# A change to a kernel

A Trainium2 kernel in raw Bass. Each change is traced through the code before it is run; then its result is given, and at the end why.

## The inputs

From the reference program:

~~~python
D_MODEL = 1024
BATCH = 1
SEQ = 256
DEPTH = 1
GDN_HEADS = 8
GDN_DK = 128
GDN_DV = 128
GDN_CONV = 4
CHUNK = 64
SC_WIDTH = D_MODEL
SC_CONV = 3
D_FF_RAW = (8 * D_MODEL + 2) // 3
D_FF = (D_FF_RAW + 255) // 256 * 256
EPS = 1e-6
N_MOD = 6
QK_W = GDN_HEADS * GDN_DK
V_W = GDN_HEADS * GDN_DV
QKV_W = 2 * QK_W + V_W
Q_OFF = 0
K_OFF = Q_OFF + QK_W
V_OFF = K_OFF + QK_W
Z_OFF = V_OFF + V_W
A_OFF = Z_OFF + V_W
BETA_OFF = A_OFF + GDN_HEADS
SCB_OFF = BETA_OFF + GDN_HEADS
SCC_OFF = SCB_OFF + SC_WIDTH
SCX_OFF = SCC_OFF + SC_WIDTH
GA_OFF = SCX_OFF + SC_WIDTH
GB_OFF = GA_OFF + D_MODEL
IN_COLS = GB_OFF + D_MODEL
DEPTH_2 = 2
N_MIXERS = 2
N_GLA = (DEPTH_2 + 1) // 2
N_MLA = DEPTH_2 // 2
GLA_HEADS = 4
GLA_DK = D_MODEL // 2 // GLA_HEADS
GLA_DV = D_MODEL // GLA_HEADS
GLA_GATE_RANK = 16
GLA_TAU = 16.0
GLA_CHUNK = 64
MLA_HEADS = 8
MLA_NOPE = 128
MLA_ROPE = 64
MLA_VDIM = 128
MLA_Q_RANK = 384
MLA_KV_RANK = 256
ROPE_THETA = 10000.0
Q_BLOCK = 128
def setup_inputs(seed=0):
    out = dict(first_inputs(seed))
    for name, value in second_inputs(seed + 1).items():
        if name != "x":
            out[name + "_2"] = value
    return out
def setup_inputs(seed=0):
    import zlib
    import numpy as np
    out = dict(_drawn_inputs(seed))
    spreads = {}
    factors = {'norm1_w': 5.473,
     'gdn_norm_w': 8.0,
     'norm2_w': 8.0,
     'norm_mix_2': 2.739,
     'norm_ffn_2': 3.241,
     'gla_g_out_2': 5.718,
     'mla_g_q_2': 8.0,
     'mla_g_kv_2': 8.0,
     'final_norm_2': 2.864}
    for name, (base, spread) in spreads.items():
        noise = np.random.default_rng([zlib.crc32(name.encode()), seed]).standard_normal(out[name].shape)
        drawn = base * np.exp(spread * noise) if base else spread * noise
        out[name] = jnp.asarray(drawn.astype(out[name].dtype))
    for name, factor in factors.items():
        out[name] = (out[name] * factor).astype(out[name].dtype)
    return out
~~~

## The kernel

This version passes the check below. Parts that the changes do not touch are left out, as marked.

~~~python
from contextlib import ExitStack
import numpy as np
import concourse.bass as bass
from concourse import mybir
F32 = mybir.dt.float32
F32R = mybir.dt.float32r
I32 = mybir.dt.int32
ALU = mybir.AluOpType
ACT = mybir.ActivationFunctionType
AX_X = mybir.AxisListType.X
P = 128
EPS = 1e-6
LOG_EXP = "natural_log_exp_and_others"
CHUNK = 64
# ... lines 15 to 17 left out
        self.ctx, self.nc, self.made = ctx, nc, {}
# ... lines 19 to 22 left out
class Stream:
    slots_filled = {}
    slot_user = {}
    blocks = 0
    def __init__(self, n, per, first, wide=1):
        cls = Stream
        self.n, self.per, self.wide = n, per, wide
        self.slots = [first + j * wide for j in range(per)] if isinstance(first, int) else first
        self.block0 = cls.blocks
        self.fill0, self.free = [], []
        for j, s in enumerate(self.slots):
            spans = range(s, s + wide)
            self.free.append(max(cls.slot_user.get(x, 0) for x in spans))
            self.fill0.append(cls.slots_filled.get(s, 0))
            cls.slots_filled[s] = self.fill0[-1] + n
            for x in spans:
                cls.slot_user[x] = self.block0 + (n - 1) * per + j + 1
        cls.blocks += n * per
        self.end = cls.blocks
    def landed(self, i, j):
        return 16 * self.fill0[j] + 16 * i + 16
    def done(self, i, j):
        return self.block0 + i * self.per + j + 1
class SplitStream:
    SLOTS = 4
    RINGS = 3 * SLOTS
    pieces = 0
    last_piece = {}
    def __init__(self, n, per, slots=SLOTS):
        self.n, self.per, self.slots = n, per, slots
        self.block0, self.piece0 = Stream.blocks, SplitStream.pieces
# ... lines 54 to 58 left out
        self.end = Stream.blocks
        self.free = [Stream.slot_user.get(s, 0) for s in range(slots)]
# ... lines 61 to 68 left out
    def done(self, i, j):
        return self.block0 + i * self.per + j + 1
    def piece(self, i, j):
        return self.piece0 + i * self.per + j + 1
def program(nc, a, out):
    x, c1, c2, pos = a["x"], a["c"], a["c_2"], a["positions_2"]
    SEQ, D = x.shape[1:]
    KB = D // P
    NT = SEQ // P
    NCH = SEQ // CHUNK
    H1 = a["gdn_a_log"].shape[1]
    W_QKV = a["gdn_conv_w"].shape[2]
    TAPS1, TAPS2 = a["gdn_conv_w"].shape[1], a["sc_conv_w"].shape[1]
    DFF = a["w_ffn_out"].shape[1]
    FB = DFF // P
# ... lines 84 to 93 left out
    NOPE, ROPE = 128, 64
# ... lines 95 to 97 left out
    ADA = 512
    T = SEQ
    ctx = ExitStack()
    with ctx:
# ... lines 102 to 119 stand in the diff
        hT = sb("hT", [P, KB, T])
        with nc.sbuf_tensor("big", [P, 4 * KB, T], F32) as big:
# ... lines 122 to 128 stand in the diff
        halves = sb("halves", [P, LEVELS, P])
# ... lines 130 to 133 left out
        vec_cols = sb("vec_cols", [P, 92])
        n1_cols = sb("n1_cols", [P, KB])
        conv_cols = sb("conv_cols", [P, TAPS1 * W_QKV // P])
        mod = sb("mod", [P, 160])
# ... lines 138 to 146 stand in the diff
        head_rows = sb("head_rows", [P, 2, H1])
        xtok = big[:, 0:KB, :].rearrange("p b t -> p (b t)").rearrange("p (n d) -> p n d", n=NT)
        sq = big[:, 3 * KB:4 * KB, :]
        def rows(ap, n):
            return ap.rearrange("(r p) -> r p", p=P) if len(ap.shape) == 1 else ap.rearrange("a (r p) -> (a r) p", p=P)
        V_N2, V_NF, V_MIX, V_FFN2, V_FIN = 0, 8, 16, 32, 48
        V_SC, V_GN, V_GG, V_GQ, V_GKV, V_BG, V_END = 56, 80, 81, 83, 86, 88, 92
# ... lines 154 to 164 left out
        SCRATCH = 12162
        with nc.sbuf_tensor("scratch", [P, SCRATCH], F32) as scratch:
            pass
        act_parts = sb("act_parts", [P, FB, 2, T], F32R)
# ... lines 169 to 282 left out
        Stream.slots_filled, Stream.slot_user, Stream.blocks, SplitStream.pieces, SplitStream.last_piece = {}, {}, 0, 0, {}
        st_h1 = SplitStream(H1, 9, slots=3)
        st_p = SplitStream(1, 3 * KB, slots=3)
        PA, O1 = KB, 2 * KB
        for at in range(SplitStream.RINGS, 2 * HALF):
            Stream.slot_user[at] = st_p.end
        st_f1, st_d1 = SplitStream(FB // 2, 4), SplitStream(KB // 2, 8)
# ... lines 290 to 308 stand in the diff
        run1 = np.cumsum(SPREAD1)
# ... lines 310 to 317 left out
        LOW_OF = {0: 0, 1: 1, 3: 2, 4: 3, 6: 4}
        FFN_OF = {1: 0, 4: 1, 6: 2}
# ... lines 320 to 345 left out
        SUM_FFN3 = SUM_MLA + A_FFN3 - A_MLA
# ... lines 347 to 356 stand in the diff
        @block.sync
        def _(sp):
# ... lines 359 to 365 left out
            def load_ada(u, w=None, col=None, halves=(0, 1)):
                if w is None:
                    w, col = ada_source(u)
# ... lines 369 to 571 left out
        def _(pe):
# ... lines 573 to 600 left out
            def norm_sum(n, fs=range(KB)):
                for f in fs:
                    if f == 0:
                        pe.wait_ge(S("norm_free"), n + 1)
                    pe.wait_ge(S("norm_sq"), KB * n + f + 1)
                    mm = pe.matmul(bank[6][:, 0:T], ones[:, :], sq[:, f, :], start=f == 0, stop=f == KB - 1)
                    if f == KB - 1:
                        mm.then_inc(S("norm_sum"), 1)
            def split_product(st, i, j, acc, x_parts, ks, kb, ready=None, part=None):
                x_high, x_low = x_parts if isinstance(x_parts, tuple) else (x_parts[:, :, 0, :], x_parts[:, :, 1, :])
                hi, lo = (w[:, j % st.slots, :].rearrange("p (k n) -> p k n", n=P) for w in (w_high, w_low))
                for n, k in enumerate(ks):
                    if part is not None and k not in part:
                        continue
                    if n == 0:
# ... lines 616 to 643 stand in the diff
                        hidden(i)
                else:
                    for i in range(2):
                        hidden(i)
                    with pe.Fori(1, n_up) as p:
                        hidden(2 * p, p - 1)
                        hidden(2 * p + 1)
# ... lines 651 to 664 stand in the diff
                            ada_sum(mac + KB * 8 + 1)
                with pe.Fori(0, st_d.n - 1) as i:
# ... lines 667 to 846 left out
            for j in range(KB):
                pe.wait_ge(S("evacuated"), st_p.done(0, PA + j) + 3 - 2)
                split_product(st_p, 0, PA + j, bank[j % 2], h1_parts, IN_PARTS[0], KB, part=[H1 - 1] if j < 2 else None)
            for j in range(KB):
                if j == KB - 1:
# ... lines 852 to 858 stand in the diff
                ada_rows(A_GLA, KB, 0, h, first=True)
            norm_sum(3)
# ... lines 861 to 872 left out
            def head2(i, gemm, chain):
                at = [0]
# ... lines 875 to 963 left out
            pe.wait_ge(S("evacuated"), st_h2.block0 + 3)
            head2(0, True, False)
            for i in range(1, H2):
                head2(i, True, True)
# ... lines 968 to 978 stand in the diff
            wl = slot(LAT, KB, MLA_COLS)
# ... lines 980 to 1099 left out
            for j in range(KB):
                for k in range(H3 - 2):
                    out_part(st_o3, OUT3, j, k, big)
            turn_weights(last)
# ... lines 1104 to 1114 stand in the diff
                for g in range(KB // 4):
# ... lines 1116 to 1123 left out
        def _(act):
            def norm(n):
                act.wait_ge(S("norm_sum"), n + 1)
                act.wait_ge(S("h_scaled"), KB * n + 1)
                if n == 0:
# ... lines 1129 to 1135 stand in the diff
                    act.activation(dst[:, f, :], dst[:, f, :], ACT.Identity, bias=mod[:, col + f:col + f + 1])\
                       .then_inc(S("h_ready"), 1)
# ... lines 1138 to 1147 stand in the diff
            act.sem_inc(S("lat_sq"), 1)
            act.sem_inc(S("evacuated"), 3)
            act.sem_inc(S("norm_free"), 1)
# ... lines 1151 to 1297 left out
            head1(H1 - 1, True, last=True)
            head1(H1, False)
# ... lines 1300 to 1311 stand in the diff
                if j:
                    mix_high(j - 1)
                high(st_p, 0, PA + j + 3, IN_PARTS)
            mix_high(KB - 1)
# ... lines 1316 to 1349 stand in the diff
                def output(i, last=False):
                    for j in range(8):
                        if j % 4 == 3:
                            b = j // 4
                            act.wait_ge(S("d_added"), FFN_OF[n] * KB + 2 * i + b + 1)
                            act.wait_ge(S("gemm_done"), st_d.done(i, j))
                            if last and b:
# ... lines 1357 to 1363 stand in the diff
                            high(st_d, i + 1, j - 5, OUT_PARTS)
# ... lines 1365 to 1383 left out
            def copy_out2(i, j, last=False):
                first = isinstance(i, int) and i == 0
# ... lines 1386 to 1416 left out
            def head2(i, gemm, chain, last=False):
# ... lines 1418 to 1436 left out
                act.wait_ge(S("evacuated"), st_h2.done(i - 1, 1) + 3)
                act.activation(r, r, ACT.Silu).then_inc(S("expo_done"), 1)
                act.preload_act_table_set(LOG_EXP)
# ... lines 1440 to 1445 stand in the diff
                act.wait_ge(S("o2_sum"), n)
                act.activation(lnb[:, 0:T], bank[4][:, 0:T], ACT.Ln, bias=eps_col[:, 0:1], scale=1.0 / (DV2 * P)).then_inc(S("o2_rn"), 1)
                act.wait_ge(S("o2_rn"), 2 * n - 1)
                act.activation(lnb[:, T:2 * T], lnb[:, 0:T], ACT.Exp, scale=-0.5).then_inc(S("o2_rn"), 1)
            head2(0, True, False)
            decays(1)
            with act.Fori(1, H2 - 1) as i:
# ... lines 1453 to 1459 stand in the diff
            def latent_square(q, t):
                if q and t == NT - 1:
                    act.wait_ge(S("gemm_done"), st_lat.end)
# ... lines 1463 to 1491 left out
            act.sem_inc(S("evacuated"), 1)
# ... lines 1493 to 1526 left out
            def attended(i):
                act.wait_ge(S("o3_done"), i + 1)
                for e in range(2):
                    dst = big[:, 2 * i + e, :] if isinstance(i, int) else big[:, bass.ds(2 * i + e, 1), :]
# ... lines 1531 to 1540 left out
                copy_values(i + 1)
# ... lines 1542 to 1548 stand in the diff
                act.wait_ge(S("turned"), KB // 2 + m + 1)
                n, g = divmod(m, KB // 4)
                act.activation(xtok[:, n, g * 512:(g + 1) * 512], bank[m % 2][:, :], ACT.Copy).then_inc(S("y_copied"), 1)
        @block.vector
        def _(dve):
# ... lines 1554 to 1574 left out
            def unit_bias(u, sums, src=ADA_BANK[:, 0:4], n=1):
                dve.wait_ge(S("ada_sum"), sums)
                cols = bass.ds(4 * (u + MOD_UNIT), 4 * n)
                dve.tensor_tensor(mod[:, cols], src, bias_cols[:, cols], ALU.add).then_inc(S("mod_ready"), 1)
            def ada_bias(b, row, n, unit):
                dve.wait_ge(S("ada_sum"), b + 1)
                dst, bias = (w[:, 4 * unit:4 * unit + 4 * n].rearrange("p (r q) -> p q r", q=4) for w in (mod, bias_cols))
                sums = ADA_BANK[:, 0:64].rearrange("p (q r) -> p q r", q=4)[:, :, row:row + n]
                dve.tensor_tensor(dst, sums, bias, ALU.add).then_inc(S("mod_ready"), 1)
            def low(st, i, j, parts):
                m, s = len(parts[j % len(parts)]) * P, j % st.slots
# ... lines 1586 to 1598 stand in the diff
                dve.scalar_tensor_tensor(parts[:, f, 1, :], hT[:, f, :], mod[:, col:col + 1], parts[:, f, 0, :].bitcast(F32), ALU.add, ALU.subtract)\
# ... lines 1600 to 1614 stand in the diff
            low(st_h1, 0, 0, IN_PARTS)
            ada_bias(0, 0, len(early), 0)
# ... lines 1617 to 1623 stand in the diff
            for j in (1, 2):
                low(st_h1, 0, j, IN_PARTS)
# ... lines 1626 to 1856 left out
            def norm_cols(n):
# ... lines 1858 to 1863 stand in the diff
                        dve.tensor_tensor(xT[:, f, :], xT[:, f, :], evac[:, f % 4, :], ALU.add).then_inc(S("o_added"), 1)
                    else:
                        dve.wait_ge(S("gemm_done"), st_p.done(0, O1 + f))
                        dve.scalar_tensor_tensor(xT[:, f, :], bank[f % 2][:, 0:T], mod[:, 2 * KB + f:2 * KB + f + 1], xT[:, f, :], ALU.mult, ALU.add)\
                           .then_inc(S("o_added"), 1)
# ... lines 1869 to 1877 stand in the diff
                        if units and last and j == 6:
                            ada_bias(units.sums + units.lone, units.lone, 8 - units.lone, units.first + units.lone + MOD_UNIT)
                        if j % 4 == 3:
                            b = j // 4
                            f = slice(2 * i + b, 2 * i + b + 1) if last else bass.ds(2 * i + b, 1)
# ... lines 1883 to 1889 stand in the diff
                                dve.tensor_tensor(xT[:, f, :], xT[:, f, :], evac[:, b, :], ALU.add).then_inc(S("d_added"), 1)
                            dve.wait_ge(S("d_added"), first + 2 * i + b + 1)
                            if last and b:
                                dve.sem_inc(S("evacuated"), 4)
                            dve.tensor_tensor(sq[:, f, :], xT[:, f, :], xT[:, f, :], ALU.mult).then_inc(S("norm_sq"), 1)
# ... lines 1895 to 1900 left out
                        if units and last and j == 4:
                            ada_copy(units.sums + units.lone, units.accs + 2, "ada_rows")
# ... lines 1903 to 1909 stand in the diff
                        dve.tensor_tensor(xT[:, j, :], xT[:, j, :], evac[:, j % 4, :], ALU.add).then_inc(S("o_added"), 1)
                    else:
                        col = gate * KB + j
                        dve.wait_ge(S("gemm_done"), st.done(0, j))
                        dve.wait_ge(S("evacuated"), st.done(0, j - 1) + 3)
                        dve.scalar_tensor_tensor(xT[:, j, :], accs[j // 2][:, j % 2 * T:(j % 2 + 1) * T], mod[:, col:col + 1], xT[:, j, :],
                                                 ALU.mult, ALU.add).then_inc(S("o_added"), 1)
# ... lines 1917 to 1923 stand in the diff
                    self.first, self.up, self.down, self.c_first, self.mac, self.sums, self.accs = first, up, down, c_first, mac, sums, accs
                def some(self, n, ks, acc=None):
                    c0 = 0 if isinstance(n, int) and n < self.c_first else KB
                    if self.down:
                        if acc is None:
                            acc = acc4[:, n, :] if n < 4 else ada_acc[:, :]
# ... lines 1930 to 1937 left out
                    ada_unit(self.first + n, c0, self.mac + KB * n, ks, sums=self.sums + n)
# ... lines 1939 to 1954 stand in the diff
                        if q == 0:
                            low(st_f, i, 3, IN_PARTS)
                        elif not last:
# ... lines 1958 to 1970 stand in the diff
                            units.some(unit, [4 * half + 2 * q, 4 * half + 2 * q + 1])
# ... lines 1972 to 1985 stand in the diff
            low(st_h2, 0, 0, IN_PARTS)
            norm_scale(2, *norm_cols(2))
            norm_apply(2, xT)
            for f in range(KB):
                dve.wait_ge(S("norm_sq"), 3 * KB + f + 1)
                dve.tensor_scalar(xT[:, f, :], xT[:, f, :], mod[:, 6 * KB + f:6 * KB + f + 1], None, ALU.add).then_inc(S("h_ready"), 1)
# ... lines 1992 to 1998 stand in the diff
            for j in (1, 2, 3):
# ... lines 2000 to 2035 left out
            def head2(i, gemm=True, last=False):
# ... lines 2037 to 2082 left out
                if gemm and not last:
                    low(st_h2, i + 1, 0, IN_PARTS)
                    low(st_h2, i + 1, 1, IN_PARTS)
# ... lines 2086 to 2091 stand in the diff
                                             ALU.mult, ALU.mult).then_inc(S("o2_norm"), 1)
                dve.wait_ge(S("o2_norm"), 2 * n)
# ... lines 2094 to 2099 left out
            with dve.Fori(1, H2 - 1) as i:
# ... lines 2101 to 2107 stand in the diff
            for q in (0, 2):
                dve.tensor_scalar(neg3[:, q, :], causal_q[:, :], 1.0, 1e30, ALU.subtract, ALU.mult).then_inc(S("neg3"), 1)
# ... lines 2110 to 2138 left out
            def softmax(i):
# ... lines 2140 to 2147 left out
                for e in range(2):
# ... lines 2149 to 2151 left out
                    for t in range(NT):
                        cols = slice(t * P, 3 * P if t else P)
# ... lines 2154 to 2156 left out
            with dve.Fori(0, st_h3.n - 1) as i:
# ... lines 2158 to 2168 stand in the diff
    from concourse.bass_utils import run_bass_kernel_spmd
# ... lines 2170 to 2175 left out
    shape = arrays["in_x"].shape
# ... lines 2177 to 2180 left out
~~~

## The check

Each version is built for the chip and then run in the instruction-level simulator with its race detector on. The run must end, and the outputs must be finite and agree with the reference within bounds. A version can fail by a data race, a semaphore race, a deadlock, NaN or inf, wrong values, a read of memory that it has not written, or a refusal by the build. The simulator fills memory that was never written with NaN and refuses most reads of bytes that still belong to an earlier tile. The race detector takes semaphore waits and drains, with what follows from them, as order. Queue order serves between TensorE's matmuls and transposes, except in the row-tile case below; on another engine it does not order a compute instruction's write after an earlier compute instruction's read, whatever the distance. It also counts as data races, when nothing orders them, two engines on one PSUM bank and 32-partition quadrant, reads included; two matmuls from different row tiles of one tiling mode into one bank and quadrant; and two Pool instructions in which different Q7 cores both read or both write the same 16 partitions, the cores being counted from each operand's start partition. A wait on an engine's compute instruction covers its earlier compute instructions. Most reads of SBUF or PSUM bytes last written under another tensor's name are refused, padding included.

## Change 1, to the kernel above

~~~diff
--- before.py
+++ after.py
@@ -102,18 +102,25 @@
         S = Signals(ctx, nc)
         def sb(name, shape, dt=F32):
             return ctx.enter_context(nc.sbuf_tensor(name, shape, dt))
-        bank = [ctx.enter_context(nc.psum_tensor(f"bank{n}", [P, 512], F32)) for n in range(8)]
+        pairs = [ctx.enter_context(nc.psum_tensor(f"pair{n}", [P, 2, 512], F32)) for n in range(2)]
+        bank = [pairs[n // 2][:, n % 2, :] for n in range(4)]
+        bank += [ctx.enter_context(nc.psum_tensor(f"bank{n}", [P, 512], F32)) for n in range(4, 8)]
         ADA_BANK = bank[7]
         HALF = 9
         SLOT = KB * P
-        with nc.sbuf_tensor("ring", [P, 2 * HALF * SLOT], F32) as ring:
+        TW = T + 2
+        REST = SplitStream.RINGS + 2 * KB * T // SLOT
+        REST_AT = REST * SLOT + 2 * KB * (TW - T)
+        with nc.sbuf_tensor("ring", [P, REST_AT + (2 * HALF - REST) * SLOT], F32) as ring:
             pass
         w_raw = sb("w_raw", [P, SplitStream.SLOTS, SLOT])
         w_high = sb("w_high", [P, SplitStream.SLOTS, SLOT], F32R)
         w_low = sb("w_low", [P, SplitStream.SLOTS, SLOT], F32R)
-        h1_parts = sb("h1_parts", [P, KB, 2, T], F32R)
-        H1_SLOTS = range(SplitStream.RINGS, SplitStream.RINGS + 2 * KB * T // SLOT)
-        ring_rest = sb("ring_rest", [P, (2 * HALF - SplitStream.RINGS) * SLOT - 2 * KB * T], F32R)
+        x_space = sb("x_space", [P, 2 * KB * TW], F32R)
+        h1_parts = x_space[:, 0:2 * KB * T].rearrange("p (k a t) -> p k a t", k=KB, a=2)
+        xs_parts = x_space.rearrange("p (k a t) -> p k a t", k=KB, a=2)
+        H1_SLOTS = range(SplitStream.RINGS, REST)
+        ring_rest = sb("ring_rest", [P, (2 * HALF - REST) * SLOT], F32R)
         ada_w = sb("ada_w", [P, 2, KB // 2, ADA])
         ada_acc = sb("ada_acc", [P, ADA])
         xT = sb("xT", [P, KB, T])
@@ -122,7 +129,8 @@
             pass
         h_parts = sb("h_parts", [P, KB, 2, T], F32R)
         big_rest = sb("big_rest", [P, 2 * KB, T])
-        rstd = sb("rstd", [P, T])
+        rstd_wide = sb("rstd_wide", [P, TW])
+        rstd = rstd_wide[:, 0:T]
         lnb = sb("lnb", [P, 2 * T])
         ident = sb("ident", [P, P])
         ones = sb("ones", [P, P])
@@ -138,9 +146,10 @@
         nscale = sb("nscale", [P, KB])
         cact = sb("cact", [P, 2 * KB + 1, 47])
         row_sel = sb("row_sel", [P, 16])
-        evac = sb("evac", [P, 4, T])
+        evac_wide = sb("evac_wide", [P, 4, TW])
+        evac = evac_wide[:, :, 0:T]
         chunk_rows = evac[:, 0, :].rearrange("p (c k) -> p c k", c=2)
-        vrows = evac[:, 1:3, :].rearrange("p a t -> p (a t)")[:, 0:3 * P].rearrange("p (n k) -> p n k", n=3)
+        vrows = evac_wide[:, 1:3, :].rearrange("p a t -> p (a t)")[:, 0:3 * P].rearrange("p (n k) -> p n k", n=3)
         crows = evac[0:72, 3, 0:P]
         row_pick = evac[:, 3, P:2 * P].rearrange("p (g r) -> p g r", g=4)
         wab = sb("wab", [P, KB, 2 * H1])
@@ -290,19 +299,22 @@
         st_h2 = SplitStream(H2, 6, slots=3)
         for at in H1_SLOTS:
             Stream.slot_user[at] = st_h2.end
-        st_o2 = Stream(1, KB, [3, 7, 11, 16, 17, 0, 1, 2])
+        st_o2 = Stream(1, KB, [2, 6, 10, 3, 7, 11, 16, 17])
         st_f2, st_d2 = SplitStream(FB // 2, 4), SplitStream(KB // 2, 8)
+        for at in H1_SLOTS:
+            Stream.slot_user[at] = st_f2.end
         LAT = SplitStream.RINGS
         st_lat = Stream(1, 1, LAT, wide=6)
         st_h3 = Stream(H3 // 2, 4, 0)
         for s in range(3):
             Stream.slot_user[s] = Stream.slot_user[3]
-        st_o3 = Stream(1, KB, SplitStream.SLOTS)
+        st_o3 = Stream(1, KB, [6, 7, 10, 11, 16, 17, 2, 3])
         st_f3, st_d3 = SplitStream(FB // 2, 4), SplitStream(KB // 2, 8)
         IN_PARTS = [range(KB)]
         OUT_PARTS = [range(0, 6), range(6, 12), range(12, 17), range(17, FB)]
         def slot(s, kb=KB, n=P):
-            return ring[:, s * SLOT:s * SLOT + kb * n].rearrange("p (k n) -> p k n", k=kb)
+            at = s * SLOT if s < REST else REST_AT + (s - REST) * SLOT
+            return ring[:, at:at + kb * n].rearrange("p (k n) -> p k n", k=kb)
         SPREAD1 = [2, 6, 10, 0, 8] + [4, 2] * (LEVELS - 1) + [2] + [2] * 6 + [0]
         SPREAD1[-1] = 9 * KB - sum(SPREAD1)
         assert SPREAD1[-1] >= 0, SPREAD1
@@ -347,10 +359,12 @@
         MOD_UNIT = len(early) - A_HEAD
         def row_of(k):
             return slice(k % 4 * 32, k % 4 * 32 + 32)
-        acc2 = evac.rearrange("p b t -> p (b t)").rearrange("p (n a) -> p n a", a=ADA)
+        acc2 = evac_wide.rearrange("p b t -> p (b t)")[:, 0:4 * T].rearrange("p (n a) -> p n a", a=ADA)
         acc4 = big[:, 2 * KB:3 * KB, :].rearrange("p b t -> p (b t)").rearrange("p (n a) -> p n a", a=ADA)
         OUT2 = bank[0:3] + [ADA_BANK]
         OUT3 = bank[0:4]
+        HIDDEN = pairs[::-1]
+        DOWN = bank[2:4]
         eps_col = sb("eps_col", [P, 1])
         causal_q = sb("causal_q", [P, P])
         block = ctx.enter_context(nc.Block())
@@ -616,28 +630,37 @@
                         pe.wait_ge(S("split"), st.piece(i, j))
                     if ready:
                         pe.wait_ge(S(ready[0]), ready[1] + k + 1)
-                    pe.matmul(acc[:, 0:T], hi[:, n, :], x_high[:, k, :], start=k == 0, stop=False)
-                    pe.matmul(acc[:, 0:T], hi[:, n, :], x_low[:, k, :], start=False, stop=False)
-                    mm = pe.matmul(acc[:, 0:T], lo[:, n, :], x_high[:, k, :], start=False, stop=k == kb - 1)
+                    cols = acc[:, 0:x_high.shape[-1]]
+                    pe.matmul(cols, hi[:, n, :], x_high[:, k, :], start=k == 0, stop=False)
+                    pe.matmul(cols, hi[:, n, :], x_low[:, k, :], start=False, stop=False)
+                    mm = pe.matmul(cols, lo[:, n, :], x_high[:, k, :], start=False, stop=k == kb - 1)
                     if n == len(ks) - 1:
                         mm.then_inc(S("gemm_done"), 1)
             def ffn(n, st_f, st_d, mac, n_up, n_down, lone=False):
                 m = FFN_OF[n]
                 parts_made = LOW_OF[n] * KB
                 def hidden(i, unit=None, up4=False):
+                    first = isinstance(i, int) and i == 0
                     for j in range(4):
-                        pe.wait_ge(S("evacuated"), st_f.done(i, j) + 3 - 2)
-                        split_product(st_f, i, j, bank[j % 2], h_parts, IN_PARTS[0], KB, ready=("h_low", parts_made) if j == 0 else None)
+                        if j % 2 == 0:
+                            pe.wait_ge(S("evacuated"), st_f.done(i, j + 1) + 3 - 4)
+                        elif first:
+                            pe.wait_ge(S("evacuated"), st_f.block0 + 3)
+                        if first and j == 0:
+                            pe.wait_ge(S("shift_low"), m + 1)
+                        split_product(st_f, i, j, HIDDEN[j // 2][:, j % 2, :], xs_parts, IN_PARTS[0], KB, ready=("h_low", parts_made) if j == 0 else None)
+                        if first and j == 0:
+                            norm_sum(n, range(KB - 2 if n == 1 else 3, KB))
                         if unit is not None and j == 2:
                             unit_sum(mac + KB * (unit + 1), accs=[acc4[:, 0] if lone else ada_acc])
                         if up4 and j == 2:
                             acc_rows([acc4[:, u] for u in range(4)], 0, mac + KB * 4, first=True)
                 if n_down:
+                    hidden(0)
                     if lone:
-                        with pe.Fori(0, 2) as i:
-                            hidden(i)
+                        hidden(1)
                         hidden(2, unit=0)
-                    with pe.Fori(3 if lone else 0, 8) as i:
+                    with pe.Fori(3 if lone else 1, 8) as i:
                         hidden(i)
                     hidden(8, up4=True)
                     with pe.Fori(9, st_f.n) as i:
@@ -651,14 +674,14 @@
                     hidden(2 * n_up, n_up - 1)
                     with pe.Fori(2 * n_up + 1, st_f.n) as i:
                         hidden(i)
-                pe.wait_ge(S("evacuated"), st_d.block0 + 3 - 1)
+                pe.wait_ge(S("evacuated"), st_d.block0 + 3 - 2)
                 def output(i, last=False, down4=False):
                     for j in range(8):
                         if j % 4 == 0:
                             if last and j:
                                 norm_sum(n + 1, range(KB - 2))
                             pe.wait_ge(S("evacuated"), st_d.done(i, j) + 3 - 5)
-                        split_product(st_d, i, j, bank[j // 4], act_parts, OUT_PARTS[j % 4], FB, ready=("act_low", m * FB) if j < 4 else None)
+                        split_product(st_d, i, j, DOWN[j // 4], act_parts, OUT_PARTS[j % 4], FB, ready=("act_low", m * FB) if j < 4 else None)
                         if down4 and j == 2:
                             acc_rows([ada_acc[:, :]] + [acc4[:, u] for u in range(3)], 4, mac + KB * 8)
                         if down4 and j == 5:
@@ -852,7 +875,6 @@
                     norm_sum(1, range(KB - 2))
                 pe.wait_ge(S("evacuated"), st_p.done(0, O1 + j) + 3 - 2)
                 split_product(st_p, 0, O1 + j, bank[j % 2], h_parts, IN_PARTS[0], KB, ready=("part_low", 3) if j == 0 else None)
-            norm_sum(1, range(KB - 2, KB))
             ffn(1, st_f1, st_d1, MAC_FFN1, 5, 3)
             pe.wait_ge(S("mod_ready"), 4)
             for h in range(2):
@@ -968,11 +990,10 @@
             head2(H2, False, True)
             pe.wait_ge(S("head2_out"), H2)
             for j in range(KB):
-                if j >= 6:
-                    norm_sum(4, range(3 * (j - 6), 3 * (j - 5)))
+                if j == 6:
+                    norm_sum(4, range(3))
                 for k in range(KB - DV2, KB):
                     out_part(st_o2, OUT2, j, k, big)
-            norm_sum(4, range(KB - 2, KB))
             ffn(4, st_f2, st_d2, MAC_FFN2, 5, 3, lone=True)
             pe.wait_ge(S(f"landed{LAT}"), st_lat.landed(0, 0))
             pe.wait_ge(S("evacuated"), st_lat.block0 + 3)
@@ -1104,11 +1125,10 @@
             values(last)
             pe.wait_ge(S("o3"), H3)
             for j in range(KB):
-                if j >= 6:
-                    norm_sum(6, range(3 * (j - 6), 3 * (j - 5)))
+                if j == 6:
+                    norm_sum(6, range(3))
                 for k in range(H3 - 2, H3):
                     out_part(st_o3, OUT3, j, k, big)
-            norm_sum(6, range(KB - 2, KB))
             ffn(6, st_f3, st_d3, MAC_FFN3, 2, 0)
             pe.wait_ge(S("h_scaled"), 8 * KB + 1)
             for n in range(NT):
@@ -1129,7 +1149,7 @@
                     act.wait_ge(S("mod_ready"), 1)
                 act.activation(lnb[:, 0:T], bank[6][:, 0:T], ACT.Ln, bias=eps_col[:, 0:1], scale=1.0 / D).then_inc(S("norm_free"), 1)
                 act.wait_ge(S("norm_free"), n + 2)
-                act.activation(rstd[:, :], lnb[:, 0:T], ACT.Exp, scale=-0.5).then_inc(S("rstd"), 1)
+                act.activation(rstd, lnb[:, 0:T], ACT.Exp, scale=-0.5).then_inc(S("rstd"), 1)
             def shift(n, dst, col):
                 for f in range(KB):
                     act.wait_ge(S("h_scaled"), KB * n + f + 2)
@@ -1138,10 +1158,12 @@
             def copy_out(st, i, j, dst, nacc, func=ACT.Copy, scale=1.0, bank_of=None):
                 act.wait_ge(S("gemm_done"), st.done(i, j))
                 return act.activation(dst, bank[(j % nacc)][:, 0:T], func, scale=scale).then_inc(S("evacuated"), 1)
-            def high(st, i, j, parts):
+            def high(st, i, j, parts, free=None):
                 m, s = len(parts[j % len(parts)]) * P, j % st.slots
                 act.wait_ge(S(f"landed{s}"), st.landed(i, j))
-                if st is not st_h1 or not (isinstance(i, int) and i == 0 and j < st.slots):
+                if free is not None:
+                    act.wait_ge(S("gemm_done"), free)
+                elif st is not st_h1 or not (isinstance(i, int) and i == 0 and j < st.slots):
                     act.wait_ge(S("gemm_done"), st.done(i, j) - st.slots)
                 act.activation(w_high[:, s, 0:m], w_raw[:, s, 0:m], ACT.Copy).then_inc(S("rounded"), 1)
             act.sem_inc(S("o_rn"), 1)
@@ -1300,12 +1322,25 @@
             def mix_high(j):
                 act.wait_ge(S("mix_ready"), j + 1)
                 act.activation(h_parts[:, j, 0, :], hT[:, j, :], ACT.Copy).then_inc(S("part_high"), 1)
-            def out_pairs(st, accs, base, gate):
+            def x_high(n, f, shift_sec):
+                act.wait_ge(S("o_added"), 4 + FFN_OF[n] * KB + f + 1)
+                if f == 0:
+                    shift = mod[:, shift_sec * KB:(shift_sec + 1) * KB].rearrange("p (k a) -> p k a", a=1)
+                    act.wait_ge(S("nscale"), n + 2)
+                    act.activation(xs_parts[:, :, 0, T:TW], shift.broadcast_to([P, KB, TW - T]), ACT.Copy).then_inc(S("shift_high"), 1)
+                act.activation(xs_parts[:, f, 0, 0:T], xT[:, f, :], ACT.Copy, scale=nscale[:, f:f + 1]).then_inc(S("h_ready"), 1)
+                act.activation(sq[:, f, :], xT[:, f, :], ACT.Square).then_inc(S("norm_sq"), 1)
+            def out_pairs(st, accs, base, gate, n, shift_sec):
                 for j in range(KB - 1):
                     act.wait_ge(S("o_added"), base + j + 1)
                     act.wait_ge(S("gemm_done"), st.done(0, j | 1))
                     act.activation(evac[:, j % 4, :], accs[j // 2][:, j % 2 * T:(j % 2 + 1) * T], ACT.Copy,
                                    scale=mod[:, gate * KB + j:gate * KB + j + 1]).then_inc(S("evacuated"), 1)
+                    if j % 2:
+                        x_high(n, j - 1, shift_sec)
+                        x_high(n, j, shift_sec)
+                for f in (KB - 2, KB - 1):
+                    x_high(n, f, shift_sec)
             for j in range(KB):
                 act.wait_ge(S("mixed"), j + 1)
                 copy_out(st_p, 0, PA + j, evac[:, j % 2, :], 2)
@@ -1316,34 +1351,37 @@
             for j in range(KB - 1):
                 act.wait_ge(S("o_added"), j + 1)
                 copy_out(st_p, 0, O1 + j, evac[:, j % 4, :], 2, scale=mod[:, 2 * KB + j:2 * KB + j + 1])
+                if j:
+                    x_high(1, j - 1, 3)
                 if O1 + j + 3 < st_p.per:
                     high(st_p, 0, O1 + j + 3, IN_PARTS)
+                else:
+                    high(st_f1, 0, O1 + j + 3 - st_p.per, IN_PARTS, free=st_p.done(0, O1 + j))
+            for f in (KB - 2, KB - 1):
+                x_high(1, f, 3)
             def ffn(n, st_f, st_d, shift_sec):
-                act.wait_ge(S("gemm_done"), st_f.block0)
-                high(st_f, 0, 0, IN_PARTS)
+                high(st_f, 0, 2, IN_PARTS, free=st_f.block0)
                 norm(n)
-                for f in range(KB):
-                    act.wait_ge(S("h_scaled"), KB * n + f + 2)
-                    col = shift_sec * KB + f
-                    act.activation(h_parts[:, f, 0, :], hT[:, f, :], ACT.Identity, bias=mod[:, col:col + 1]).then_inc(S("h_ready"), 1)
-                    if f % 4 == 3:
-                        high(st_f, 0, f // 4 + 1, IN_PARTS)
                 act.preload_act_table(ACT.Silu)
                 first = FFN_OF[n] * FB
                 def hidden(i, last=False):
-                    for j in range(4):
-                        act.wait_ge(S("ffn_free"), first + 2 * i + j // 2 + 1)
-                        copy_out(st_f, i, j, evac[:, j, :], 2, func=ACT.Silu if j % 2 == 0 else ACT.Copy)
-                        if j < 1:
-                            high(st_f, i, j + 3, IN_PARTS)
+                    for q in range(2):
+                        if q == 0:
+                            high(st_f, i, 3, IN_PARTS)
                         elif not last:
-                            high(st_f, i + 1, j - 1, IN_PARTS)
+                            high(st_f, i + 1, 1, IN_PARTS)
                         else:
-                            high(st_d, 0, j - 1, OUT_PARTS)
-                        if j % 2:
-                            dst = act_parts[:, 2 * i + j // 2, 0, :] if last else act_parts[:, bass.ds(2 * i + j // 2, 1), 0, :]
-                            act.wait_ge(S("ffn_act"), first + 2 * i + j // 2 + 1)
-                            act.activation(dst, evac[:, j - 1, :], ACT.Copy).then_inc(S("act_high"), 1)
+                            high(st_d, 0, 1, OUT_PARTS)
+                        if not last:
+                            high(st_f, i + 1, 2 * q, IN_PARTS)
+                        else:
+                            high(st_d, 0, 2 * q, OUT_PARTS)
+                        gate = evac_wide[:, 2 * q, :]
+                        act.wait_ge(S("evacuated"), st_f.done(i, 2 * q + 1) + 3)
+                        act.activation(gate[:, 0:T], gate[:, 0:T], ACT.Silu, bias=gate[:, T:T + 1]).then_inc(S("silu"), 1)
+                        dst = act_parts[:, 2 * i + q, 0, :] if last else act_parts[:, bass.ds(2 * i + q, 1), 0, :]
+                        act.wait_ge(S("ffn_act"), first + 2 * i + q + 1)
+                        act.activation(dst, gate[:, 0:T], ACT.Copy).then_inc(S("act_high"), 1)
                 with act.Fori(0, st_f.n - 1) as i:
                     hidden(i)
                 hidden(st_f.n - 1, last=True)
@@ -1357,7 +1395,7 @@
                                 continue
                             col = (shift_sec + 2) * KB + 2 * i + b
                             scale = mod[:, col:col + 1] if last else mod[:, bass.ds(2 * i + ((shift_sec + 2) * KB + b), 1)]
-                            act.activation(evac[:, b, :], bank[b][:, 0:T], ACT.Copy, scale=scale).then_inc(S("evacuated"), 4)
+                            act.activation(evac[:, b, :], DOWN[b][:, 0:T], ACT.Copy, scale=scale).then_inc(S("evacuated"), 4)
                         if j < 5:
                             high(st_d, i, j + 3, OUT_PARTS)
                         elif not last:
@@ -1440,6 +1478,8 @@
                 copies(5)
                 act.wait_ge(S("o2_done"), n)
                 act.activation(sq_o.rearrange("p d t -> p (d t)"), bank[5][:, :], ACT.Square).then_inc(S("o2_sq"), 1)
+                if not gemm:
+                    high(st_f2, 0, 0, IN_PARTS, free=st_h2.end)
                 copies(6)
                 if gemm:
                     decays(n + 1)
@@ -1453,7 +1493,8 @@
                 head2(i, True, True)
             head2(H2 - 1, True, True, last=True)
             head2(H2, False, True)
-            out_pairs(st_o2, OUT2, KB, 10)
+            high(st_f2, 0, 1, IN_PARTS, free=st_h2.end)
+            out_pairs(st_o2, OUT2, KB, 10, 4, 11)
             ffn(4, st_f2, st_d2, 11)
             norm(5)
             shift(5, hT, 14 * KB)
@@ -1542,7 +1583,9 @@
             softmax(st_h3.n - 1)
             copy_weights(st_h3.n - 1)
             attended(st_h3.n - 1)
-            out_pairs(st_o3, OUT3, 2 * KB, 16)
+            for j in range(2):
+                high(st_f3, 0, j, IN_PARTS, free=st_d2.end)
+            out_pairs(st_o3, OUT3, 2 * KB, 16, 6, 17)
             ffn(6, st_f3, st_d3, 17)
             norm(7)
             for m in range(NT * KB // 4):
@@ -1586,13 +1629,23 @@
                 dve.wait_ge(S("rounded"), st.piece(i, j))
                 dve.tensor_tensor(w_low[:, s, 0:m], w_raw[:, s, 0:m], w_high[:, s, 0:m].bitcast(F32), ALU.subtract)\
                    .then_inc(S("split"), 1)
-            def norm_scale(n, w_cols, sc_col):
+            def norm_cols_scaled(n, w_cols, sc_col):
                 dve.wait_ge(S("nscale"), n + 1)
                 dve.wait_ge(S("h_scaled"), KB * n + 1)
                 dve.scalar_tensor_tensor(nscale[:, :], mod[:, sc_col:sc_col + KB], 1.0, w_cols, ALU.add, ALU.mult)\
                    .then_inc(S("nscale"), 1)
                 dve.wait_ge(S("nscale"), n + 2)
+            def norm_scale(n, w_cols, sc_col):
+                norm_cols_scaled(n, w_cols, sc_col)
                 dve.wait_ge(S("rstd"), n + 1)
+            def x_low(n, f, shift_sec):
+                dve.wait_ge(S("h_ready"), KB * n + f + 1)
+                if f == 0:
+                    shift = mod[:, shift_sec * KB:(shift_sec + 1) * KB].rearrange("p (k a) -> p k a", a=1).broadcast_to([P, KB, TW - T])
+                    dve.wait_ge(S("shift_high"), FFN_OF[n] + 1)
+                    dve.tensor_tensor(xs_parts[:, :, 1, T:TW], shift, xs_parts[:, :, 0, T:TW].bitcast(F32), ALU.subtract).then_inc(S("shift_low"), 1)
+                dve.scalar_tensor_tensor(xs_parts[:, f, 1, 0:T], xT[:, f, :], nscale[:, f:f + 1], xs_parts[:, f, 0, 0:T].bitcast(F32),
+                                         ALU.mult, ALU.subtract).then_inc(S("h_low"), 1)
             def h_low(n, f, parts):
                 col = NORMS[n][1] - KB + f
                 dve.wait_ge(S("h_ready"), KB * n + f + 1)
@@ -1600,15 +1653,15 @@
                    .then_inc(S("h_low"), 1)
             def norm_apply(n, dst):
                 for f in range(KB):
-                    dve.scalar_tensor_tensor(dst[:, f, :], xT[:, f, :], nscale[:, f:f + 1], rstd[:, :], ALU.mult, ALU.mult)\
+                    dve.scalar_tensor_tensor(dst[:, f, :], xT[:, f, :], nscale[:, f:f + 1], rstd, ALU.mult, ALU.mult)\
                        .then_inc(S("h_scaled"), 1)
+            dve.memset(rstd_wide[:, T:TW], 1.0).then_inc(S("ones_ready"), 1)
             dve.memset(eps_col[:, :], EPS).then_inc(S("mod_ready"), 1)
             dve.sem_inc(S("h_scaled"), 1)
             dve.sem_inc(S("nscale"), 1)
             dve.sem_inc(S("mixed"), 2)
             dve.sem_inc(S("o_added"), 4)
             dve.sem_inc(S("d_added"), 2)
-            dve.sem_inc(S("ffn_free"), 2)
             dve.wait_ge(S("c_ready"), 3)
             dve.wait_ge(S("ada_rows"), 1)
             ada_copy(0, 2)
@@ -1617,7 +1670,7 @@
             dve.wait_ge(S("mod_ready"), 2)
             norm_scale(0, n1_cols[:, :], KB)
             for f in range(KB):
-                dve.scalar_tensor_tensor(hT[:, f, :], xT[:, f, :], nscale[:, f:f + 1], rstd[:, :], ALU.mult, ALU.mult).then_inc(S("h_scaled"), 1)
+                dve.scalar_tensor_tensor(hT[:, f, :], xT[:, f, :], nscale[:, f:f + 1], rstd, ALU.mult, ALU.mult).then_inc(S("h_scaled"), 1)
                 if f:
                     h_low(0, f - 1, h1_parts)
             h_low(0, KB - 1, h1_parts)
@@ -1858,6 +1911,7 @@
                 w_col, sc_col = NORMS[n]
                 return vec_cols[:, w_col:w_col + KB], sc_col
             def add_blocks():
+                norm_cols_scaled(1, *norm_cols(1))
                 for f in range(KB):
                     if f < KB - 1:
                         dve.wait_ge(S("evacuated"), st_p.done(0, O1 + f) + 3)
@@ -1869,9 +1923,13 @@
                     dve.wait_ge(S("o_added"), 4 + f + 1)
                     if f == KB - 1:
                         dve.sem_inc(S("evacuated"), 1)
-                    dve.tensor_tensor(sq[:, f, :], xT[:, f, :], xT[:, f, :], ALU.mult).then_inc(S("norm_sq"), 1)
+                    if f:
+                        x_low(1, f - 1, 3)
                     if O1 + f + 3 < st_p.per:
                         low(st_p, 0, O1 + f + 3, IN_PARTS)
+                    elif f < KB - 1:
+                        low(st_f1, 0, O1 + f + 3 - st_p.per, IN_PARTS)
+                x_low(1, KB - 1, 3)
             def add_down(st, first, gate, units=None):
                 def blocks(i, last=False):
                     for j in range(8):
@@ -1883,7 +1941,7 @@
                             if last and b:
                                 col = gate + KB - 1
                                 dve.wait_ge(S("gemm_done"), st.done(i, j))
-                                dve.scalar_tensor_tensor(xT[:, KB - 1, :], bank[b][:, 0:T], mod[:, col:col + 1], xT[:, KB - 1, :], ALU.mult, ALU.add)\
+                                dve.scalar_tensor_tensor(xT[:, KB - 1, :], DOWN[b][:, 0:T], mod[:, col:col + 1], xT[:, KB - 1, :], ALU.mult, ALU.add)\
                                    .then_inc(S("d_added"), 1)
                             else:
                                 dve.wait_ge(S("evacuated"), st.done(i, j) + 3)
@@ -1903,7 +1961,7 @@
                 with dve.Fori(0, st.n - 1) as i:
                     blocks(i)
                 blocks(st.n - 1, last=True)
-            def add_pairs(st, accs, first, gate):
+            def add_pairs(st, accs, first, gate, n, shift_sec):
                 for j in range(KB):
                     if j < KB - 1:
                         dve.wait_ge(S("evacuated"), st.done(0, j) + 3)
@@ -1917,7 +1975,9 @@
                     dve.wait_ge(S("o_added"), first + j + 1)
                     if j == KB - 1:
                         dve.sem_inc(S("evacuated"), 1)
-                    dve.tensor_tensor(sq[:, j, :], xT[:, j, :], xT[:, j, :], ALU.mult).then_inc(S("norm_sq"), 1)
+                    if j:
+                        x_low(n, j - 1, shift_sec)
+                x_low(n, KB - 1, shift_sec)
             class Units:
                 def __init__(self, first, up, down, c_first, mac, sums, accs=0, lone=0):
                     self.lone = lone
@@ -1939,16 +1999,9 @@
                 def bias(self, n):
                     unit_bias(self.first + n, self.sums + n + 1)
             def ffn(n, st_f, st_d, units):
-                low(st_f, 0, 0, IN_PARTS)
-                norm_scale(n, *norm_cols(n))
-                for f in range(KB):
-                    dve.scalar_tensor_tensor(hT[:, f, :], xT[:, f, :], nscale[:, f:f + 1], rstd[:, :], ALU.mult, ALU.mult)\
-                       .then_inc(S("h_scaled"), 1)
-                    if f:
-                        h_low(n, f - 1, h_parts)
-                h_low(n, KB - 1, h_parts)
-                for j in (1, 2):
-                    low(st_f, 0, j, IN_PARTS)
+                low(st_f, 0, 2, IN_PARTS)
+                dve.wait_ge(S("ones_ready"), 1)
+                dve.wait_ge(S("rstd"), n + 1)
                 first = FFN_OF[n] * FB
                 def hidden(i, last=False, unit=None, half=0):
                     for q in range(2):
@@ -1958,13 +2011,17 @@
                             low(st_f, i + 1, 1, IN_PARTS)
                         else:
                             low(st_d, 0, 1, OUT_PARTS)
-                        prod = evac[:, 2 * q, :]
-                        dve.wait_ge(S("evacuated"), st_f.done(i, 2 * q + 1) + 3)
-                        dve.tensor_tensor(prod, prod, evac[:, 2 * q + 1, :], ALU.mult).then_inc(S("ffn_act"), 1)
+                        both = evac_wide[:, 2 * q:2 * q + 2, :]
+                        prod, up = evac[:, 2 * q, :], evac_wide[:, 2 * q + 1, :]
+                        dve.wait_ge(S("gemm_done"), st_f.done(i, 2 * q + 1))
+                        scale = rstd_wide[:, :].rearrange("p (a t) -> p a t", a=1).broadcast_to([P, 2, TW])
+                        dve.tensor_tensor(both, HIDDEN[q][:, :, 0:TW], scale, ALU.mult).then_inc(S("evacuated"), 2)
                         if not last:
                             low(st_f, i + 1, 2 * q, IN_PARTS)
                         else:
                             low(st_d, 0, 2 * q, OUT_PARTS)
+                        dve.wait_ge(S("silu"), 2 * H1 + first + 2 * i + q + 1)
+                        dve.scalar_tensor_tensor(prod, up[:, 0:T], up[:, T:T + 1], prod, ALU.add, ALU.mult).then_inc(S("ffn_act"), 1)
                         if last and q == 0 and not units.down:
                             units.bias(units.up - 1)
                         if unit is not None:
@@ -1972,14 +2029,14 @@
                         dve.wait_ge(S("act_high"), first + 2 * i + q + 1)
                         f = slice(2 * i + q, 2 * i + q + 1) if last else bass.ds(2 * i + q, 1)
                         dve.tensor_tensor(act_parts[:, f, 1, :], prod, act_parts[:, f, 0, :].bitcast(F32), ALU.subtract).then_inc(S("act_low"), 1)
-                        dve.wait_ge(S("act_low"), first + 2 * i + q + 1)
-                        dve.sem_inc(S("ffn_free"), 1)
                 for i in range(2 * units.up):
                     hidden(i, unit=i // 2, half=i % 2)
                 if 2 * units.up < st_f.n - 1:
                     with dve.Fori(2 * units.up, st_f.n - 1) as i:
                         hidden(i)
                 hidden(st_f.n - 1, last=True)
+                dve.wait_ge(S("evacuated"), st_f.end + 3)
+                dve.sem_inc(S("h_scaled"), KB)
                 add_down(st_d, 2 + FFN_OF[n] * KB, {1: 5, 4: 13, 6: 19}[n] * KB, units if units.down else None)
             add_blocks()
             ffn(1, st_f1, st_d1, Units(A_FFN1, 5, 3, 4, MAC_FFN1, SUM_FFN1, ACC_HEAD))
@@ -1992,7 +2049,7 @@
             dve.wait_ge(S("h_ready"), 3 * KB)
             norm_scale(3, *norm_cols(3))
             for f in range(KB):
-                dve.scalar_tensor_tensor(hT[:, f, :], xT[:, f, :], nscale[:, f:f + 1], rstd[:, :], ALU.mult, ALU.mult).then_inc(S("h_scaled"), 1)
+                dve.scalar_tensor_tensor(hT[:, f, :], xT[:, f, :], nscale[:, f:f + 1], rstd, ALU.mult, ALU.mult).then_inc(S("h_scaled"), 1)
                 if f:
                     h_low(3, f - 1, h1_parts)
             h_low(3, KB - 1, h1_parts)
@@ -2086,6 +2143,8 @@
                 if gemm:
                     dve.wait_ge(S("att"), 8 * n)
                     decays(i + 1)
+                if not gemm:
+                    low(st_f2, 0, 0, IN_PARTS)
                 dve.wait_ge(S("o2_rn"), 2 * n)
                 for d in range(DV2):
                     dve.scalar_tensor_tensor(on2[:, d, :], bank[5][:, d * T:(d + 1) * T], vec_cols[:, V_GG + d:V_GG + d + 1], lnb[:, T:2 * T],
@@ -2101,7 +2160,9 @@
                 head2(i)
             head2(H2 - 1, last=True)
             head2(H2, gemm=False)
-            add_pairs(st_o2, OUT2, 4 + KB, 10)
+            norm_cols_scaled(4, *norm_cols(4))
+            low(st_f2, 0, 1, IN_PARTS)
+            add_pairs(st_o2, OUT2, 4 + KB, 10, 4, 11)
             ffn(4, st_f2, st_d2, Units(A_FFN2, 5, 3, 0, MAC_FFN2, SUM_FFN2, ACC_HEAD + 2, 1))
             norm_scale(5, *norm_cols(5))
             norm_apply(5, hT)
@@ -2158,11 +2219,14 @@
                 softmax(i)
                 rotate_queries(i + 1)
             softmax(st_h3.n - 1)
-            add_pairs(st_o3, OUT3, 4 + 2 * KB, 16)
+            norm_cols_scaled(6, *norm_cols(6))
+            for j in range(2):
+                low(st_f3, 0, j, IN_PARTS)
+            add_pairs(st_o3, OUT3, 4 + 2 * KB, 16, 6, 17)
             ffn(6, st_f3, st_d3, Units(A_FFN3, 2, 0, 0, MAC_FFN3, SUM_FFN3))
             dve.wait_ge(S("rstd"), 8)
             for f in range(KB):
-                dve.scalar_tensor_tensor(hT[:, f, :], xT[:, f, :], vec_cols[:, V_FIN + f:V_FIN + f + 1], rstd[:, :], ALU.mult, ALU.mult)\
+                dve.scalar_tensor_tensor(hT[:, f, :], xT[:, f, :], vec_cols[:, V_FIN + f:V_FIN + f + 1], rstd, ALU.mult, ALU.mult)\
                    .then_inc(S("h_scaled"), 1)
 def kernel(**inputs):
     from concourse import bacc
~~~

### Trace

**Step 1, hunks in order.**
- Tensors: `pairs` (two [P,2,512] PSUM tensors) replace banks 0-3. `ring` is resized, with `REST`/`REST_AT`. `x_space` carries `h1_parts` and `xs_parts`. `rstd_wide` and `evac_wide` get TW=258 columns, and `vrows` and `acc2` are rebased.
- Streams: slots of `st_o2` and `st_o3`, `slot_user` of `H1_SLOTS` = `st_f2.end`, `slot()`, `HIDDEN`, `DOWN`.
- PE: `split_product` width, `ffn` waits and banks, `norm_sum` moved into `hidden(0)`.
- ACT: `high(free=)`, `x_high`, `out_pairs`, `ffn` with Silu bias, early `high` of `st_f*`.
- DVE: `norm_cols_scaled`, `x_low`, the `rstd_wide` memset, `add_blocks`/`add_pairs`, `ffn` evacuating PSUM, `ffn_free` removed, `sem_inc(h_scaled, KB)`.

**Step 2, arithmetic.** Is the result the same? The old input was x·nscale·rstd + shift. The new product gives W(x·nscale) in columns 0:256 and W·shift in 256:258. `rstd_wide` multiplies the first by rstd and the last by the memset 1.0. Gate is `Silu(gate + gate[:,T])`; up is `(up + up[:,T]) * prod`. rstd depends only on the token column, so it commutes with W. The values agree.

**Step 3, layout.** Split rings take 3·4·1024 = 12288 words and `x_space` takes 8·2·258 = 4128, total 16416. `REST_AT` = 16·1024 + 32 = 16416. Slots 16 and 17 lie at 16416 and 17440, inside `ring_rest`. `slot(LAT)` reads 8·704 = 5632 words from 12288 up to 17920, within 18464. `vrows` needs 384 of 516 contiguous words. The tensors' own sizes grow by 168 bytes per partition; left-out tensors prevent a total.

**Step 4, operands.** A matmul output is 258 fp32 columns in one bank. The DVE evacuation has one PSUM input [P,2,258] (the two banks), one SBUF broadcast, and an SBUF output. Only one tensor comes from PSUM, as the Trainium skill's PSUM page requires.

**Step 5, hidden banks.** With B=`st_f.block0`: PE j=0 waits `evacuated` B+1, then writes bank 2. In ffn 4, OUT2's bank 2 held j=4,5, whose evacuations reach B-2+3 = B+1. In ffn 6 the same holds for OUT3. j=1 waits B+3, so bank 3 (OUT3 j=6,7) is free. For i=1: j=0 waits B+5, reached by the q=0 `+2`; j=2 waits B+7, reached by q=1. The last trip keeps that pattern. `output` starts in bank 2 after `st_d.block0 + 1`, which is the last q=0 evacuation. j=4 waits `st_d.block0+3`. No two engines meet in a bank.

**Step 6, can increments of `evacuated` swap?** DVE's first `+2` needs gemm_done(0,1), and PE j=1 first waits B+3, so every ACT increment precedes it. ACT's `+4` in `st_d` waits gemm_done(0,3), which needs the last `act_low`, issued after DVE's last `+2`. Each wait has a fixed set of increments.

**Step 7, is `ffn_free` missed?** DVE rewrites `both` at (i+1,q), and its own earlier `act_low` (i,q) read `prod`. DVE waits gemm_done(i+1,2q+1), and PE for that waited split(i+1,2q+1). For q=0 that is `low(st_f, i + 1, 1)`, issued after act_low(i,0). For q=1 it is `low(st_f, i+1, 3)`, at the head of the next trip, after act_low(i,1). A wait on an engine's compute instruction covers its earlier compute instructions, so the write is ordered. ACT's reads of gate are covered by `act_high`, and `up` by `ffn_act` then `act_high`. ACT's first output write of evac follows act_low through gemm_done.

**Step 8, `out_pairs` against `add_pairs`.** ACT j=1: evacuates 1, then x_high(0), x_high(1); the latter needs o_added for 1, which needs only evacuated(1). DVE j=1 adds, then x_low(0) waits h_ready(0). Middle, DVE j=6: adds 6, x_low(5) was made ready at ACT j=5. Last: DVE adds 7 after gemm_done; ACT then does x_high(6), x_high(7). Waits are `4+FFN_OF*KB+f+1`: 5, 13, 21 at f=0, matching `first` 4, 12, 20. PE's `norm_sum(n, range(3))` at j=6 needs x_high(2), done at ACT j=3. For ffn 1, f=5 is produced at ACT j=6, before PE's last block needs it. There is no cycle.

**Step 9, early weights.** For st_f1, j=5,6 on ACT give pieces 0,1 with free `st_p.done(0,21)` and `(0,22)`, the last users of slots 0 and 1. DVE makes them at f=5,6. For st_f2, slots 0,1 of each split ring (0,1,4,5,8,9) are not in `st_o2`'s list, and free is `st_h2.end`. For st_f3, `st_o3` avoids the same six, and w_high 0,1 were last used before `st_d2.end`. Piece 2 waits `st_f.block0`.

**Step 10, x_space reuse.** In ffn 1, h1_parts' last PE reader is the PA block, before the O1 gemms ACT waits for. In ffn 4, ACT waited `st_h2.end`. The lat load into slots 12-17 gets free `st_f2.end`. In ffn 6 all 258 columns of both halves are rewritten: PE waits `shift_low` and eight `h_low`. Both views have the same tensor name.

**Step 11, nscale and rstd.** `norm_cols_scaled` waits `h_scaled` 9, 33, 49; each count still holds, since ffn adds KB by `sem_inc` after waiting `evacuated` `st_f.end + 3`. The next `norm` overwrites rstd only after that. The final `8*KB+1` is still met. Whether DVE's earlier writes of the norm-1 scale columns of `mod` are covered at `add_blocks` depends on left-out lines.

**Step 12, unseen lines.** The SP order is left out. Slot 2 now comes first in `st_o2`, and lat waits for `st_f2.end`; either would hang if SP issued them before the remaining h2 or f2 loads. Any out-of-sight users of `silu` (the constant 2·H1) and `ones_ready` would matter too: another early increment of `ones_ready` could give a semaphore race. No printed line shows a conflict.

**Step 13, weighing.** No fault follows from the printed lines. The riskiest new access is DVE's write of `both` without `ffn_free`; it is closed by the gemm_done wait through `split`. The remaining doubt is a hang through SP's load order. The forecast is that the version passes.

Verdict before the run: it passes the check (chance of passing: 72 in 100).

### Result

The version passed the check. It also gave the right result on a Trainium2 chip.

## Why change 1 passed

A near version deadlocked:

~~~text
DeadlockException: Deadlock detected!
simulate(): machine quiescent with 25 timeline(s) still parked — deadlock:
  core 0 I-10020: parked on SemWait { wait: SyncWait { sync_type: semaphore, id: 117, ant_name: Some("gemm_done"), wait_mode: sem_ge_imm, wait_value: Some(204), wait_reg: None }, receive_overhead_ns: 8 }
  core 0 I-12912: parked on SemWait { wait: SyncWait { sync_type: semaphore, id: 141, ant_name: Some("evacuated"), wait_mode: sem_ge_imm, wait_value: Some(206), wait_reg: None }, receive_overhead_ns: 7 }
[cut]
~~~

From that version to this one:

~~~diff
--- before.py
+++ after.py
@@ -651,5 +651,5 @@
                         split_product(st_f, i, j, HIDDEN[j // 2][:, j % 2, :], xs_parts, IN_PARTS[0], KB, ready=("h_low", parts_made) if j == 0 else None)
                         if first and j == 0:
-                            norm_sum(n, range(KB - 2, KB))
+                            norm_sum(n, range(KB - 2 if n == 1 else 3, KB))
                         if unit is not None and j == 2:
                             unit_sum(mac + KB * (unit + 1), accs=[acc4[:, 0] if lone else ada_acc])
@@ -991,6 +991,6 @@
             pe.wait_ge(S("head2_out"), H2)
             for j in range(KB):
-                if j >= 6:
-                    norm_sum(4, range(3 * (j - 6), 3 * (j - 5)))
+                if j == 6:
+                    norm_sum(4, range(3))
                 for k in range(KB - DV2, KB):
                     out_part(st_o2, OUT2, j, k, big)
@@ -1126,6 +1126,6 @@
             pe.wait_ge(S("o3"), H3)
             for j in range(KB):
-                if j >= 6:
-                    norm_sum(6, range(3 * (j - 6), 3 * (j - 5)))
+                if j == 6:
+                    norm_sum(6, range(3))
                 for k in range(H3 - 2, H3):
                     out_part(st_o3, OUT3, j, k, big)
@@ -1337,6 +1337,7 @@
                     act.activation(evac[:, j % 4, :], accs[j // 2][:, j % 2 * T:(j % 2 + 1) * T], ACT.Copy,
                                    scale=mod[:, gate * KB + j:gate * KB + j + 1]).then_inc(S("evacuated"), 1)
-                    if j:
+                    if j % 2:
                         x_high(n, j - 1, shift_sec)
+                        x_high(n, j, shift_sec)
                 for f in (KB - 2, KB - 1):
                     x_high(n, f, shift_sec)
~~~

The order could most easily break in the output blocks before ffn 4 and 6. ACT's evacuation of block 6 waits `st.done(0, j | 1)`, so it needs PE's block 7. PE must therefore ask for nothing before block 7 that ACT makes only after evacuating 6.

The near version asked for it. At j=7 PE ran `norm_sum(4, range(3, 6))`, which needs `norm_sq` for f=5, while ACT issued `x_high(n, 5)` in its trip j=6, behind that wait.

The message fits. `st_o2.block0` is 72+24+44+32+24 = 196, so `gemm_done` 204 is `st_o2.done(0, 7)`, likely ACT at j=6. `evacuated` 206 is `done(0, 6) + 3`, likely DVE at j=6. PE's own line is cut.

This version keeps only `if j == 6: norm_sum(4, range(3))`. Its f=2 comes from ACT's trip j=3, which needs blocks up to 3. Squares 3 to 7 are summed in `hidden(0)`, after all eight output blocks. `if j % 2` also moves x_high(5) to trip 5. By the code either change alone would break this cycle; not run separately. The 6-block has the same form with `range(3)`.

The deciding rule, from the code: each engine meets its waits in queue order, so a wait must not depend on work queued behind a wait on that same engine's later output.

The trace in hindsight. Step 8 decided it: `norm_sum(n, range(3))` at j=6 needs x_high(2), done at ACT j=3, and f=5 in ffn 1 comes at ACT j=6, whose evacuation waits only for block 6. It did not quote `j | 1`, the wait that makes this place dangerous. Steps 11 and 12 left open SP's load order, the `mod` columns, `silu` and `ones_ready`; the clean run settles them for this version. Step 12's hang was a guess that did not occur.

To carry over. When work such as a norm sum is placed between output matmuls and its inputs now come from the engine that evacuates those outputs, check for each trip that the producer's earlier waits, paired ones like `j | 1` included, need no block after the sum.
